# A change to a kernel

A Trainium2 kernel in Tile. Each change is traced through the code before it is run; then its result is given, and at the end why.

## The inputs

From the reference program:

~~~python
D_MODEL = 1024
BATCH = 1
SEQ = 1024
DEPTH = 1
DEC_BATCH = 1
DEC_SEQ = 32
PAST_LEN = 2048
CHUNK = 64
A_HEADS = 16
A_KV_HEADS = 2
A_HEAD_DIM = 64
A_GROUP = A_HEADS // A_KV_HEADS
WINDOW = 128
WIN_CHUNKS = WINDOW // CHUNK
A_Q_W = A_HEADS * A_HEAD_DIM
A_KV_W = A_KV_HEADS * A_HEAD_DIM
NUM_BUCKETS = 32
MAX_DISTANCE = 128
B_HEADS = 8
B_KEY_DIM = 128
B_VAL_DIM = D_MODEL // B_HEADS
B_KEY_W = B_HEADS * B_KEY_DIM
B_VAL_W = B_HEADS * B_VAL_DIM
D_FF = 2816
CONV_W = 3
PLE_DIM = 256
EPS = 1e-6
NEG_INF = -1e30
_SPLIT_SIZES = (A_Q_W, A_KV_W, A_KV_W, B_KEY_W, B_KEY_W, B_VAL_W, B_VAL_W, D_MODEL, D_MODEL)
IN_COLS = sum(_SPLIT_SIZES)
SPLIT_POINTS = tuple(int(s) for s in np.cumsum(_SPLIT_SIZES)[:-1])
kernel_name = "hybrid_swa_hgrn2_convffn_stream_step"
_drawn_inputs = setup_inputs
def setup_inputs(seed: int = 0) -> dict:
    key = jax.random.key(seed)
    ks = jax.random.split(key, 32)
    f32 = jnp.float32
    def nrm(k, shape, scale):
        return jax.random.normal(k, shape, f32) * scale
    def gain(k, shape):
        return 1.0 + 0.05 * jax.random.normal(k, shape, f32)
    w_cache = min(WINDOW, PAST_LEN)
    return {
        "x_prompt": nrm(ks[0], (BATCH, SEQ, D_MODEL), 1.0),
        "x_sample": nrm(ks[1], (DEC_BATCH, DEC_SEQ, D_MODEL), 1.0),
        "cache_win_k": nrm(ks[2], (DEPTH, DEC_BATCH, w_cache, A_KV_HEADS, A_HEAD_DIM), 1.0),
        "cache_win_v": nrm(ks[3], (DEPTH, DEC_BATCH, w_cache, A_KV_HEADS, A_HEAD_DIM), 1.0),
        "state_hgrn": nrm(ks[4], (DEPTH, DEC_BATCH, B_HEADS, B_KEY_DIM, B_VAL_DIM), 0.5),
        "cache_ffn_conv": nrm(ks[5], (DEPTH, DEC_BATCH, CONV_W - 1, D_FF), 1.0),
        "p_prompt": nrm(ks[6], (DEPTH, BATCH, SEQ, PLE_DIM), 1.0),
        "p_sample": nrm(ks[7], (DEPTH, DEC_BATCH, DEC_SEQ, PLE_DIM), 1.0),
        "rel_bias_table": nrm(ks[8], (NUM_BUCKETS, A_HEADS), 0.5),
        "lb_logits": nrm(ks[9], (DEPTH + 1, B_KEY_W), 0.5),
        "g_pre_mix": gain(ks[10], (DEPTH, D_MODEL)),
        "w_in": nrm(ks[11], (DEPTH, D_MODEL, IN_COLS), D_MODEL ** -0.5),
        "attn_sinks": nrm(ks[12], (DEPTH, A_HEADS), 0.5),
        "g_hgrn_out": gain(ks[13], (DEPTH, B_VAL_DIM)),
        "w_br_a": nrm(ks[14], (DEPTH, A_Q_W, D_MODEL), A_Q_W ** -0.5),
        "w_br_b": nrm(ks[15], (DEPTH, B_VAL_W, D_MODEL), B_VAL_W ** -0.5),
        "w_out": nrm(ks[16], (DEPTH, D_MODEL, D_MODEL), D_MODEL ** -0.5),
        "g_post_mix": gain(ks[17], (DEPTH, D_MODEL)),
        "g_pre_ffn": gain(ks[18], (DEPTH, D_MODEL)),
        "w_up": nrm(ks[19], (DEPTH, D_MODEL, 2 * D_FF), D_MODEL ** -0.5),
        "w_conv": nrm(ks[20], (DEPTH, CONV_W, D_FF), CONV_W ** -0.5),
        "b_conv": nrm(ks[21], (DEPTH, D_FF), 0.02),
        "w_down": nrm(ks[22], (DEPTH, D_FF, D_MODEL), D_FF ** -0.5),
        "g_post_ffn": gain(ks[23], (DEPTH, D_MODEL)),
        "w_ple": nrm(ks[24], (DEPTH, PLE_DIM, D_MODEL), PLE_DIM ** -0.5),
        "w_ple_gate": nrm(ks[25], (DEPTH, D_MODEL, D_MODEL), D_MODEL ** -0.5),
    }
def setup_inputs(seed=0):
    import zlib
    import numpy as np
    out = dict(_drawn_inputs(seed))
    spreads = {}
    factors = {'attn_sinks': 8.0, 'b_conv': 4.99}
    for name, (base, spread) in spreads.items():
        noise = np.random.default_rng([zlib.crc32(name.encode()), seed]).standard_normal(out[name].shape)
        drawn = base * np.exp(spread * noise) if base else spread * noise
        out[name] = __import__('jax').numpy.asarray(drawn.astype(out[name].dtype))
    for name, factor in factors.items():
        out[name] = (out[name] * factor).astype(out[name].dtype)
    return out
~~~

## The kernel

This version passes the check below. Parts that the changes do not touch are left out, as marked.

~~~python
from contextlib import ExitStack
import numpy as np
import concourse.bass as bass
import concourse.tile as tile
from concourse import mybir
from concourse.masks import make_identity
from concourse._compat import with_exitstack
F32 = mybir.dt.float32
F32R = mybir.dt.float32r
I32 = mybir.dt.int32
AF = mybir.ActivationFunctionType
ALU = mybir.AluOpType
# ... lines 13 to 20 left out
T = 1056
# ... lines 22 to 24 left out
H = 264
# ... lines 26 to 51 left out
):
    nc = tc.nc
    PSUM = bass.MemoryType.PSUM
    cp = ctx.enter_context(tc.tile_pool(name="cp", bufs=1, side="left"))
    wp = ctx.enter_context(tc.tile_pool(name="wp", bufs=1, side="left"))
# ... lines 57 to 63 left out
    def right(name, bufs=1):
        return tc.tile_pool(name=name, bufs=bufs, side="right", reuse_waits="tile")
    dma, gdma = nc.sync.dma_start, nc.gpsimd.dma_start
    V, S, G, E = nc.vector, nc.scalar, nc.gpsimd, nc.tensor
# ... lines 68 to 75 left out
    ones = cp.tile([P, 1], F32, name="ones")
    V.memset(ones[:], 1.0)
# ... lines 78 to 137 left out
        raws.append(raw or wp.tile([P, kt, n], F32, tag="wr", name=nm("wr"), bufs=2))
# ... lines 139 to 167 left out
    def rsqrt(pool, out, v, n, bufs=2):
# ... lines 169 to 248 left out
    with right("ap") as ap:
# ... lines 250 to 424 left out
        def h_sums(k):
            hs = [aq.tile([P, 384], F32, tag=f"hs{a}", name=nm("hs")) for a in range(4)]
            b11, b12, b21, b22 = (t[:] for t in hs)
# ... lines 428 to 431 left out
            V.tensor_tensor(b11, b11, b12, op=ALU.subtract)
            V.tensor_tensor(b12, b12, b22, op=ALU.subtract)
            V.tensor_tensor(b22, b22, b11, op=ALU.add)
            V.tensor_tensor(b21, b21, b22, op=ALU.subtract)
            for j, b in enumerate((b22, b12, b11, b21)):
# ... lines 437 to 443 left out
        with tc.tile_pool(name="np", bufs=1, side="right", reuse_waits="tile") as np_:
# ... lines 445 to 591 left out
            S.activation(first[:], ones[:], AF.Sqrt)
# ... lines 593 to 718 left out
        for i in range(8):
# ... lines 720 to 738 left out
            for j in range(9):
                at = lo_ + (hi_ - lo_) * j // 9
                small.setdefault(at, []).append(lambda i=i, j=j: scores(i, j))
                small.setdefault(at + 3, []).append(lambda i=i, j=j: turn(i, j))
                if j % 2 or j == 8:
                    js = (8,) if j == 8 else (j - 1, j)
                    small.setdefault(at + 5, []).append(lambda i=i, js=js: values(i, js))
# ... lines 746 to 827 left out
    with right("bp") as bp:
        def bt(tag, cols, bufs, dt=F32):
# ... lines 830 to 998 left out
                d["S"] = bp.tile([P, P], F32, tag="S", name=nm("S"), bufs=3)
# ... lines 1000 to 1018 left out
            new = bp.tile([P, P], F32, tag="S", name=nm("S"), bufs=3)
# ... lines 1020 to 1068 left out
        def at(m, f, *a):
            small.setdefault(m, []).append(lambda: f(*a))
# ... lines 1071 to 1073 left out
        for j, m in ((1, 0), (2, 2), (3, 3)):
            at(m, t_split_late, j)
        for h in range(8):
# ... lines 1077 to 1079 left out
            at(m0 + 11, decay, h)
            for g in range(3):
                at(m0 + 12 + 3 * g, factors, h, g)
            at(m0 + (14 if h else 16), k_turn, h, 0)
            at(m0 + (17 if h else 19), k_turn, h, 1)
            at(m1, v_turn, h, 0)
            at(m1 + 3, v_turn, h, 1)
            at(m1 + 6, k_turn, h, 2)
            at(m1 + 8, v_turn, h, 2)
            last = h == 7
            for j in range(9):
                t_in = m1 + 2 + (j if last else j * 3 // 2)
                at(t_in, tile_in, h, j)
                at(t_in + (1 if last else 2), tile_out, h, j)
            for g, m in enumerate((12, 13, 15) if last else (16, 18, 21)):
                at(m1 + m, group_out, h, g)
# ... lines 1096 to 1104 left out
        at(len(pieces) - 3, back)
        at(len(pieces) - 2, more)
# ... lines 1107 to 1142 left out
        lq = ctx.enter_context(
            tc.tile_pool(name="lq", bufs=1, side="left", reuse_waits="tile"))
# ... lines 1145 to 1201 left out
    def norm_sums(pool, sq, tiles, scale):
# ... lines 1203 to 1206 left out
        for i, (c, m_) in enumerate(tiles):
            E.matmul(t[:m_, i:i + 1], sq[:, c:c + m_], ones[:], start=True, stop=True)
# ... lines 1209 to 1212 left out
        return rs
    z = [page(lq, g, [P, 8, H], "z") for g in range(4)]
    ops = [[None] * 7, [None] * 7]
    where = (("l4", "l6", "l7", "r0", "r1", "r2", "l5"), ("r3", "r5", "r6", "r7", "l0", "l1", "r4"))
    octx = ExitStack()
    foctx = ExitStack()
    fo = foctx.enter_context(right("fo"))
    rbT = fo.tile([P, T], F32, name="rbT")
    oz = octx.enter_context(right("oz"))
    sqz = [fo.tile([P, H], F32, tag=f"sqz{g}", name=nm("sqz")) for g in range(4)]
    x1q = [[None, None] for _ in range(4)]
    def z_out(c, g, b):
        S.mul(z[g][:, c, :].bitcast(F32), b[:, :H], gph[:, c:c + 1])
        if c == 0:
            S.activation(sqz[g][:], b[:, :H], AF.Square)
        else:
            sq = oz.tile([P, H], F32, tag="sq", name=nm("sq"), bufs=2)
            S.activation(sq[:], b[:, :H], AF.Square)
            V.tensor_tensor(sqz[g][:], sqz[g][:], sq[:], op=ALU.add)
    rss = {}
    def x_load(g):
        if g > 1:
            t = page(lq, g - 2, [P, 8, H], "x")[:].bitcast(F32)
            x1q[g] = [t[:, 0:4, :], t[:, 4:8, :]]
            for i in range(2):
                gdma(x1q[g][i], xt_d[:, 4 * i:4 * i + 4, H * g:H * g + H])
            return
        for i in range(2):
            x1q[g][i] = oz.tile([P, 4, H], F32, tag="x4", name=nm("x4"), bufs=3)
            gdma(x1q[g][i][:], xt_d[:, 4 * i:4 * i + 4, H * g:H * g + H])
    def sums88(t, g, sq):
        for i in range(3):
            o = t[:88, 3 * (g % 2) + i:3 * (g % 2) + i + 1]
            for k, q in enumerate(sq):
                E.matmul(o, q[:, 88 * i:88 * i + 88], ones[:], start=k == 0, stop=k == len(sq) - 1)
    def pair_norm(p, scale, t=None, late=False):
        sums = t is None
        t = t or tr_bank()
        v = fo.tile([P, 6], F32, tag="nv", name=nm("nv"), bufs=1)
        rs = fo.tile([P, 6], F32, tag="nr", name=nm("nr"), bufs=1)
        V.memset(v[:], 1.0)
        for g in (2 * p, 2 * p + 1) if sums else ():
            sums88(t, g, [sqz[g]])
        V.tensor_scalar(v[:88], t[:88, 0:6], scale, EPS, op0=ALU.mult, op1=ALU.add)
        rsqrt(fo, rs[:], v[:], 6, 1)
        def rows():
            for h in range(2):
                o = H * (2 * p + h)
                norm_rows(rs[:, 3 * h:3 * h + 3], T88, rbT[:, o:o + H])
        if sums and not late:
            rows()
        return rows
    def x1_sum(g, i):
        rb = rbT[:, H * g:H * g + H]
        zz = z[g][:, 4 * i:4 * i + 4, :].bitcast(F32)
        x = x1q[g][i]
        V.tensor_tensor(zz, zz, rb.unsqueeze(1).to_broadcast([P, 4, H]), op=ALU.mult)
        V.tensor_tensor(x[:], x[:], zz, op=ALU.add)
        gdma(x1_d[:, 4 * i:4 * i + 4, H * g:H * g + H], x[:])
    def x1_gain(g, i, ks=range(4)):
        for k in ks:
            S.mul(z[g][:, 4 * i + k, :].bitcast(F32), x1q[g][i][:, k, :], g_ffn[:, 4 * i + k:4 * i + k + 1])
    def x1_part(g):
        for i in range(2):
            x1_sum(g, i)
            x1_gain(g, i)
    def x1_squares(g):
        for i in range(2):
            x = x1q[g][i]
            S.activation(x[:], x[:], AF.Square)
            V.tensor_tensor(x[:, 0:2, :], x[:, 0:2, :], x[:, 2:4, :], op=ALU.add)
            if i == 0:
                sqz[g] = fo.tile([P, H], F32, tag=f"sqz{g}", name=nm("sq1"))
                V.tensor_tensor(sqz[g][:], x[:, 0, :], x[:, 1, :], op=ALU.add)
            else:
                V.tensor_tensor(x[:, 0, :], x[:, 0, :], x[:, 1, :], op=ALU.add)
                V.tensor_tensor(sqz[g][:], sqz[g][:], x[:, 0, :], op=ALU.add)
    def x1_square(g, i):
        x = x1q[g][i]
        S.activation(x, x, AF.Square)
# ... lines 1293 to 1298 stand in the diff
    def op_part(p, j, src):
        at = where[p][j]
        t = ops[p][j] = page(lq if at[0] == "l" else rp, at[1], [P, 2, 4, H], "op")
        S.copy(t[:, 0], src)
        V.tensor_tensor(t[:, 1], src, t[:, 0].bitcast(F32), op=ALU.subtract)
    def build_ops(p):
        def part(j, src):
            op_part(p, j, src)
        q0, q1 = z[2 * p], z[2 * p + 1]
        b11, b21 = q0[:, 0:4, :].bitcast(F32), q0[:, 4:8, :].bitcast(F32)
        b12, b22 = q1[:, 0:4, :].bitcast(F32), q1[:, 4:8, :].bitcast(F32)
        part(0, b11)
        V.tensor_tensor(b11, b11, b12, op=ALU.subtract)
        V.tensor_tensor(b12, b12, b22, op=ALU.subtract)
        yield
        part(6, b22)
        V.tensor_tensor(b22, b22, b11, op=ALU.add)
        part(1, b22)
        yield
        part(2, b21)
        V.tensor_tensor(b21, b21, b22, op=ALU.subtract)
        part(3, b12)
        yield
        part(4, b11)
        yield
        part(5, b21)
        yield
    ple_w, pT = [], {}
    def p_load(g):
        pool, tag = (oz, "pc") if g < 2 else (wp, "wr")
        xs = pool.tile([P, 2, 2, H], F32R, tag=tag, name=nm("pc"), bufs=2)
        dma(xs[:].bitcast(F32), pc_d[g][:])
        pT[g] = xs
    def ple_product(g, beside):
        xs = pT.pop(g)
        for c in range(8):
            if c % 4 == 0:
                t = oz.tile([P, 4, H], F32, tag="x4", name=nm("ple"), bufs=3)
            if c % 2 == 0:
                b = pf.tile([P, 2, 512], F32, tag="st", name=nm("st"), bufs=3)
            product(b[:, c % 2, :H], ple_w[c // 4], slice((c % 4) * P, (c % 4 + 1) * P),
                    [xs[:, 0, k, :] for k in range(2)], [xs[:, 1, k, :] for k in range(2)],
                    ((0, 0), (1, 1)))
            if c % 2:
                S.copy(t[:, c % 4 - 1:c % 4 + 1, :], b[:, :, :H])
            if c % 4 == 3:
                gdma(ple_d[:, c - 3:c + 1, H * g:H * g + H], t[:])
            for f in beside.pop(8 * g + c, ()):
                f()
    raw_w, ready_w = {}, []
    def unit_raw(u):
        pool, tag = (wp, "wr") if u % 2 == 0 else (fp, "wx")
        t = []
        for h in (0, DFF):
            t.append(pool.tile([P, KT, P], F32, tag=tag, name=nm("wu"), bufs=2))
            dma(t[-1][:], rows_cols(w_up, 0, h + u * P, P, KT)[0])
        raw_w[u] = t
    def unit_parts(u, s1, place, out):
        f1, f2 = raw_w.pop(u)
        a11, a12, a21, a22 = f1[:, 0:4, :], f1[:, 4:8, :], f2[:, 0:4, :], f2[:, 4:8, :]
        def parts(i, src):
            t = place(i)
            S.copy(t[:, 0], src)
            V.tensor_tensor(t[:, 1], src, t[:, 0].bitcast(F32), op=ALU.subtract)
            out(i, t)
        adder = V if u < 1 else G
        parts(0, a11)
        adder.tensor_tensor(s1, a21, a22, op=ALU.add)
        adder.tensor_tensor(a21, a11, a21, op=ALU.add)
        adder.tensor_tensor(a11, a11, s1, op=ALU.add)
        yield
        parts(1, a11)
        yield
        parts(2, a12)
        adder.tensor_tensor(a12, a12, a11, op=ALU.add)
        yield
        for i, src in enumerate((a21, s1, a22, a12)):
            parts(3 + i, src)
            yield
    def part_tile(i=0):
        return wp.tile([P, 2, 4, P], F32R, tag="wb", name=nm("wt"), bufs=8)
# ... lines 1380 to 1382 left out
        bufs = [page(lq, 6 + i, [P, 2, 2, 4, P], "pw") for i in range(2)]
# ... lines 1384 to 1421 left out
            if i == 3 and u + 1 < NF:
                unit_raw(u + 1)
            n_parts[0] += 1
    early = early_parts()
    for p in range(2):
        for c in range(8):
            if p and c == 5:
                load_ple()
            w = next_w(2)
            for g in (2 * p, 2 * p + 1):
                z_out(c, g, block(w, ALL, Ra[g], Rb[g], KS, H))
                if p == 0 and (c, g) != (0, 0):
                    next(early, None)
            if p == 0:
                if c == 6:
                    x_load(0)
                continue
            if c == 0:
                pair_norm(0, 0.25 / D)
                x1_part(0)
            if c == 1:
                x1_squares(0)
                x_load(1)
                x1_part(1)
                op0 = build_ops(0)
            if 2 <= c < 6:
                next(op0)
            if c == 4:
                x1_squares(1)
                p_load(0)
                p_load(1)
            if c == 6:
                for _ in op0:
                    pass
                x_load(2)
                x_load(3)
                p_load(2)
                p_load(3)
    qctx.close()
    qctx = ExitStack()
    pf = qctx.enter_context(tc.tile_pool(name="pf", bufs=1, space=PSUM, reuse_waits="tile"))
    for i in range(4):
        load_part(i)
    t = tr_bank()
    v = fo.tile([P, 12], F32, tag="nv", name="nv2", bufs=1)
    rs = fo.tile([P, 12], F32, tag="nr", name="nr2", bufs=1)
    V.memset(v[:], 1.0)
    for g in (0, 1):
        sums88(t[:, 6:12], g, [sqz[g]])
    for g in (2, 3):
        sums88(t, g, [sqz[g]])
    for a, sc in ((0, 0.25 / D), (6, 1.0 / D)):
        V.tensor_scalar(v[:88, a:a + 6], t[:88, a:a + 6], sc, EPS, op0=ALU.mult, op1=ALU.add)
    rsqrt(fo, rs[:], v[:], 12, 1)
    def rows(p):
        for h in range(2):
            o, a = H * (2 * p + h), 6 * (1 - p) + 3 * h
            norm_rows(rs[:, a:a + 3], T88, rbT[:, o:o + H])
    beside = {}
    def at(m, f, *a, on=()):
        def run():
            with behind(*on):
                f(*a)
        beside.setdefault(m, []).append(run)
    def minus(a, b):
        V.tensor_tensor(a, a, b, op=ALU.subtract)
    def q_rows(g, i):
        return z[g][:, 4 * i:4 * i + 4, :].bitcast(F32)
    b11, b21, b12, b22 = q_rows(2, 0), q_rows(2, 1), q_rows(3, 0), q_rows(3, 1)
    at(6, rows, 1, on=(E,))
    at(9, rows, 0, on=(E,))
    for n, (g, i) in enumerate(((2, 0), (2, 1), (3, 0), (3, 1))):
        at(7, x1_sum, g, i)
        for h in range(2):
            at((11, 13, 17, 19)[n] + h, x1_gain, g, i, (2 * h, 2 * h + 1), on=(S,))
    at(15, op_part, 1, 0, b11, on=(S,))
    at(16, op_part, 1, 2, b21, on=(S,))
    at(18, minus, b11, b12)
    at(21, op_part, 1, 6, b22, on=(S,))
    at(21, minus, b12, b22)
# ... lines 1502 to 1508 stand in the diff
    octx.close()
    fctx = ExitStack()
    fp = fctx.enter_context(right("fp"))
    us0 = fp.tile([P, T + 2], F32, tag="a", name="us0", bufs=2)[:, 0:T]
    Sp = page(lq, 3, [P, 4, 2, H], "Sp")
    s1c, U2, nU3, t12 = (Sp[:, i].bitcast(F32) for i in range(4))
    rb4 = rbT[:].rearrange("p (a h c) -> p a h c", a=2, h=2)
    def ff_tail(f, ab, u):
        w0, w1, w2 = (cvec[:, j * NF + f:j * NF + f + 1] for j in range(3))
        bc = cvec[:, 3 * NF + f:3 * NF + f + 1]
        n = T + 2
        a = fp.tile([P, T + 2], F32, tag="a", name=nm("a"), bufs=2)
        V.tensor_copy(tails[:, 0, :, f], ab[:, 1024:1026])
        V.tensor_copy(tails[:, 1, :, f], ab[:, 1058:1060])
        with behind(V):
            V.tensor_copy(ab[:, 1026:1028], cach[:].rearrange("p (j f) -> p j f", j=2)[:, :, f])
        S.activation(a[:], ab[:, 0:n], AF.Identity, scale=w0, bias=bc)
        V.scalar_tensor_tensor(a[:], ab[:, 1:1 + n], w1, a[:], op0=ALU.mult, op1=ALU.add)
        V.scalar_tensor_tensor(a[:], ab[:, 2:2 + n], w2, a[:], op0=ALU.mult, op1=ALU.add)
        S.activation(a[:], a[:], AF.Gelu_apprx_tanh)
        V.tensor_tensor(u, u, rbT[:], op=ALU.mult)
        V.tensor_tensor(u[:, 0:1024], a[:, 0:1024], u[:, 0:1024], op=ALU.mult)
        V.tensor_tensor(u[:, 1024:T], a[:, 1026:1058], u[:, 1024:T], op=ALU.mult)
        dma(act_d[f][:], u)
    def last_ops(n):
        if n == 0:
            unit_raw(1)
        if n < 3:
            load_part(4 + n)
        with behind(S, V):
# ... lines 1539 to 1548 stand in the diff
        ab = fp.tile([P, 4 + T], F32, tag="ab", name=nm("ab"), bufs=2)
        G.memset(ab[:, 0:2], 0.0)
        us = us0 if u == 0 else Up[:, u % 2, :].bitcast(F32)
        us4 = us.rearrange("p (a h c) -> p a h c", a=2, h=2)
        w = {}
        def mults(i, t, first, ps):
            n = 7 * u + i
            if i not in w:
                w[i] = ready_w[n]
            for p in ps:
                for k in range(4):
                    wh, wl = w[i][:, 0, k, :], w[i][:, 1, k, :]
                    xh, xl = ops[p][i][:, 0, k, :], ops[p][i][:, 1, k, :]
                    o = t[:, p, 0:H]
                    E.matmul(o, wh, xh, start=first and k == 0, stop=False, skip_group_check=True)
                    E.matmul(o, wh, xl, start=False, stop=False, skip_group_check=True)
                    E.matmul(o, wl, xh, start=False, stop=k == 3, skip_group_check=True)
        def v(t, ps):
            return t[:, ps[0]:ps[-1] + 1, 0:H]
        def after(i, ps):
            x, y, zz = v(X, ps), v(Y, ps), v(Z, ps)
            sl = slice(ps[0], ps[-1] + 1)
            if i == 0:
                S.copy(s1c[:, sl], x)
            elif i == 1:
                V.tensor_tensor(U2[:, sl], s1c[:, sl], y, op=ALU.subtract)
            elif i == 2:
                V.tensor_tensor(ab[:, 2:2 + T].rearrange("p (a h c) -> p a h c", a=2, h=2)[:, sl, 0, :],
                                x, rb4[:, sl, 0, :], op=ALU.mult)
            elif i == 3:
                V.tensor_tensor(nU3[:, sl], y, s1c[:, sl], op=ALU.subtract)
            elif i == 4:
                V.tensor_tensor(us4[:, sl, 1, :], nU3[:, sl], zz, op=ALU.subtract)
            elif i == 5:
                V.tensor_tensor(us4[:, sl, 0, :], y, s1c[:, sl], op=ALU.subtract)
            elif i == 7:
                S.copy(t12[:, sl], zz)
            elif i == 8:
                V.tensor_tensor(nU3[:, sl], nU3[:, sl], t12[:, sl], op=ALU.add)
            else:
                V.tensor_tensor(t12[:, sl], U2[:, sl], zz, op=ALU.add)
        def done():
            V.tensor_tensor(ab[:, 2:2 + T].rearrange("p (a h c) -> p a h c", a=2, h=2)[:, :, 1, 0:232],
                            t12[:, :, 0:232], rb4[:, :, 1, 0:232], op=ALU.mult)
            for p, o in ((0, 2 + 496), (1, 2 + 1026)):
                V.tensor_tensor(ab[:, o:o + 32], t12[:, p, 232:H], rb4[:, p, 1, 232:H], op=ALU.mult)
            ff_tail(u, ab, us)
        order = ((0, X, True, (0,)), (1, Y, True, (1,)), (2, X, False, (2,)), (3, Y, False, (3,)),
                 (4, Z, True, (4,)), (5, Y, False, (5,)), (6, Z, False, (6,)))
        first_ = order[:2] + ((2, X, False, ()),) + order[3:6] + ((6, Z, False, (2, 6)),)
        early = ((0, X, True, (0,)), (6, Z, True, (7,)), (2, X, False, ()), (1, Y, True, (1,)),
                 (3, Y, False, (3, 8)), (4, Z, False, (4, 6)), (5, Y, False, (2, 5)))
        for ps, steps in (((0,), first_), ((1,), early)) if u == 0 else (((0, 1), order),):
            for n, (i, t, first, then) in enumerate(steps):
                if u:
                    prepare(7 * u + n + AHEAD)
                elif ps == (1,):
                    with behind(S, V):
                        prepare(n + AHEAD + 2)
                mults(i, t, first, ps)
                if ps == (1,) and n == 1:
                    with behind(E):
                        x1_t.append(pair_norm(1, 1.0 / D, late=True))
                if ps == (1,) and n == 4:
                    with behind(E):
                        x1_t[0]()
                for a in then:
                    with behind(*((V,) if ps == (0,) and a == 2 else ())):
                        after(a, ps)
                if u == 0 and ps == (0,):
                    last_ops(n)
        done()
    Up = None
    for u in range(NF):
        if u == 1:
            Up = page(lq, 2, [P, 2, T], "Up")
        if u == NF - 1:
            limit[0] = len(plan)
            load_raw()
            load_raw()
# ... lines 1629 to 1671 left out
    def x2_rows(g):
# ... lines 1673 to 1677 left out
        elif g == 1:
# ... lines 1679 to 1801 left out
~~~

## The check

Each version is built for the chip and then run in the instruction-level simulator with its race detector on. The run must end, and the outputs must be finite and agree with the reference within bounds. A version can fail by a data race, a semaphore race, a deadlock, NaN or inf, wrong values, a read of memory that it has not written, or a refusal by the build. The simulator fills memory that was never written with NaN and refuses most reads of bytes that still belong to an earlier tile. Tile gives a tile its slot at its first write; tiles of one tag take their slots in the order in which the code first writes them, while other ready work may be reordered; a deadlock over slots is found when the kernel is built.

## Change 1, to the kernel above

~~~diff
--- before.py
+++ after.py
@@ -1293,6 +1293,8 @@
     def x1_add(g):
         a, b = x1q[g]
         V.tensor_tensor(a, a, b, op=ALU.add)
+    def x1_fold(g):
+        a, b = x1q[g]
         V.tensor_tensor(a[:, 0:2, :], a[:, 0:2, :], a[:, 2:4, :], op=ALU.add)
         sqz[g] = fo.tile([P, H], F32, tag=f"sqz{g}", name=nm("sq1"))
         V.tensor_tensor(sqz[g][:], a[:, 0, :], a[:, 1, :], op=ALU.add)
@@ -1502,7 +1504,6 @@
     at(21, lambda: V.tensor_tensor(b22, b22, b11, op=ALU.add))
     at(23, op_part, 1, 1, b22, on=(S,))
     at(23, minus, b21, b22)
-    at(25, op_part, 1, 3, b12, on=(S,))
     for g in range(4):
         ple_product(g, beside)
     assert not beside
@@ -1539,10 +1540,16 @@
             if n < 2:
                 for i in range(2):
                     x1_square(2 + n, i)
-            elif n < 4:
-                x1_add(n)
-            elif n < 6:
-                op_part(1, n, (b11, b21)[n - 4])
+            elif n == 2:
+                x1_add(2)
+            elif n == 3:
+                x1_fold(2)
+                x1_add(3)
+                S.activation(us0[:, 0:1], ones[:], AF.Gelu_apprx_tanh)
+            else:
+                if n == 4:
+                    x1_fold(3)
+                op_part(1, n if n < 6 else 3, (b11, b21, b12)[n - 4])
     x1_t = []
     def up_unit(u):
         X, Y, Z = (pf.tile([P, 2, 512], F32, tag="st", name=nm("st"), bufs=3) for _ in range(3))
~~~

### Trace

1. The hunks in order.
 - Hunk 1: `x1_add` keeps only the whole-tile add of `b` into `a`. A new `x1_fold` holds the half add, the allocation of `sqz{g}` and its write.
 - Hunk 2: `at(25, op_part, 1, 3, b12, on=(S,))` leaves the PLE phase.
 - Hunk 3: `last_ops` gets `x1_add(2)` at n = 2. At n = 3 it gets `x1_fold(2)`, `x1_add(3)` and a one-column Gelu into `us0`. At n = 4 it gets `x1_fold(3)`. Then `op_part(1, 4/5/3, b11/b21/b12)` runs at n = 4, 5, 6. Tags touched: `sqz2`, `sqz3`, `a`, the pages of ops 3, 4, 5, and reads of `z[2]`, `z[3]`.

2. Trip count of `last_ops`. `first_` has 2 + 1 + 3 + 1 = 7 steps, so n runs 0..6. At n = 6 the expression `n if n < 6 else 3` gives 3, and `(b11, b21, b12)[2]` gives b12. Each of ops 4, 5 and 3 is built exactly once. The indices are right.

3. Is `ops[1][3]` still None when it is used? With ps = (0,), `mults` reads only `ops[0]`. Column 1 starts in the following `early` pass, whose fifth entry `(3, Y, False, (3, 8))` is the first to read `ops[1][3]`. The Python assignment has been made at n = 6 of the first pass. This closes.

4. The split fold. For g = 2: squares at n = 0, add at n = 2, fold at n = 3. For g = 3: squares at n = 1, add at n = 3, fold at n = 4. Both folds read `a` after the add, and the only reader of the new sums, `pair_norm(1, 1.0 / D, late=True)`, is traced in the second pass. The allocation expression is unchanged and the old `sqz` was read by `sums88` before PLE. The values match the old order.

5. Pages of ops 4 and 5. `where[1]` is ("r3","r5","r6","r7","l0","l1","r4"), so op 4 takes l0 and op 5 takes l1. `x_load` put x1q[2] on l0 and x1q[3] on l1. The last access of x1q[2] is `x1_fold(2)` at n = 3, before op 4 at n = 4. The last access of x1q[3] is `x1_fold(3)` at n = 4, before op 5 at n = 5. The order inside each tag holds.

6. The Gelu into `us0[:, 0:1]`. Input `ones` is [P, 1] F32 in SBUF, filled by `V.memset(ones[:], 1.0)`; the output is one F32 column in SBUF, legal for ScalarE. Column 0 is later overwritten by `after(5, (0,))`, which writes `us4[:, 0:1, 0, :]`. In `first_` that is also n = 5, after n = 3. `us0` is still the first written tile of tag `a`, ahead of the `a` in `ff_tail`. This only moves a table load: the Trainium skill's ScalarE page says a switch of table sets is a load of about 2.7 µs. No wrong value results.

7. Page of op 3. It goes to r7, the page it took before at beat 25. `rp` must be live, because ops 0, 1, 2 and 6 of the same row stay in its pages and are read by every unit. The output tile raises no new question.

8. Source of op 3. `b12` is `q_rows(3, 0)`, that is `z[3][:, 0:4, :]`, and `z = [page(lq, g, [P, 8, H], "z") ...]` puts z[3] on page l3. The question is who takes l3 next. The line is `Sp = page(lq, 3, [P, 4, 2, H], "Sp")`, with `s1c, U2, nU3, t12` its four parts. So Sp takes the page of z[3], and its first write requires every access of z[3] to be finished.

9. Before the change, accesses of z[3] ended at beat 25: b22 at 21 and 23, b12 at 25. All were traced before unit 0. After it, the first write of Sp is `S.copy(s1c[:, sl], x)` in `after(0, (0,))` at n = 0, while z[3] is still read at n = 6 by both lines of `op_part`: `S.copy(t[:, 0], src)` and the V subtract. The trace now has the new tile of l3 written six steps ahead of the old tile's last read.

10. Could this be stale data rather than a wait? Sp gets its slot only at its first write, and z[3] is released only after all its accessors, the late reads included. The `S.copy` into s1c is therefore held; it does not overwrite b12. That excludes wrong values, a race and a refused read as the first event.

11. Can op 3 overtake the held copy? Other ready work may be reordered. Its inputs are final at beat 21 (`minus, b12, b22`) and nothing in it reads PSUM or Sp, so data alone would let it pass. But `last_ops` runs its block in `with behind(S, V):`, which names engines. The body of `behind` is left out. Its name and per-engine arguments fit an order edge that queues the block's S and V instructions after those already traced on those engines.

12. The chain under that reading. At n = 0, `after(0, (0,))` traces the S copy into s1c, then `last_ops(0)` traces `x1_square(2, i)` on S behind it. The S instructions that follow are x1_square(3) at n = 1, the Gelu at n = 3, op 4's copy, op 5's copy, and op 3's copy at n = 6, each behind the earlier S work. So op 3's S copy waits for the S copy into s1c, which waits for l3, which waits for op 3's S copy. V adds a second loop: `U2` at n = 1 reads s1c, and op 3's V subtract is queued behind it.

13. A limit on step 12: `load_part(4 + n)` is called just before the block and its body is left out. If it traced S work, the anchor could differ on S. The V loop of step 12 would remain through `V.tensor_tensor(U2[:, sl], s1c[:, sl], y, ...)` at n = 1, unless V work were also traced there. From n = 3 on, `load_part` is not called, while V work reading s1c continues: `nU3` at n = 3 and `us4` at n = 5 both come before the n = 6 block.

14. Weighing. Index order, folds, Gelu and pages l0, l1, r7 close. The remaining fault is page l3: Sp's first write precedes in order the last read of z[3], and the `behind(S, V)` placement takes away the reordering that could resolve it. The forecast is a slot deadlock found at build. The one reservation is that `behind` might only lower priority, in which case op 3 could slip ahead and the version would pass.

Verdict before the run: it deadlocks (chance of passing: 17 in 100).

### Result

The version deadlocked.

~~~text
DeadlockException: Deadlock detected!
Tile Sp_2377_14907 (needed by I-14925, InstTensorCopy from kernel.py::1579) is waiting for a slot of tag 'pg3' of pool 'lq' (bufs=1); all of that tag's slots are held by z_2197_13365.
Tile wu_2440_15651 (needed by I-15652, InstDMACopy from kernel.py::1356) is waiting for a slot of tag 'wr' of pool 'wp' (bufs=2); all of that tag's slots are held by wu_2404_15152, wu_2405_15154.
Tile ab_2423_15421 (needed by I-15422, InstMemset from kernel.py::1557) is waiting for a slot of tag 'ab' of pool 'fp' (bufs=2); all of that tag's slots are held by ab_2381_14911, ab_2412_15206.
Tile wu_2425_15426 (needed by I-15427, InstDMACopy from kernel.py::1356) is waiting for a slot of tag 'wx' of pool 'fp' (bufs=2); all of that tag's slots are held by wu_2382_14926, wu_2383_14928.
If the tiles on a line above must be live at the same time, raise bufs= for their tag or give some of them another tag.
  line 1806, in kernel: nc = build([(n, a.shape) for n, a in named.items()])
  line 1799, in build: with tile.TileContext(nc) as tc:
~~~

## Trying a fix

Steps 8 to 12 found this fault: tag 'pg3' of pool 'lq' is page l3, z_2197_13365 is z[3], and I-14925 is the held first write of Sp_2377_14907. Op 3 must read b12 before that write; beat 25 does so, with its output on r7 as before.

~~~diff
--- before.py
+++ after.py
@@ -1505,4 +1505,5 @@
     at(23, op_part, 1, 1, b22, on=(S,))
     at(23, minus, b21, b22)
+    at(25, op_part, 1, 3, b12, on=(S,))
     for g in range(4):
         ple_product(g, beside)
@@ -1547,8 +1548,8 @@
                 x1_add(3)
                 S.activation(us0[:, 0:1], ones[:], AF.Gelu_apprx_tanh)
-            else:
+            elif n < 6:
                 if n == 4:
                     x1_fold(3)
-                op_part(1, n if n < 6 else 3, (b11, b21, b12)[n - 4])
+                op_part(1, n, (b11, b21)[n - 4])
     x1_t = []
     def up_unit(u):
~~~

All reads of z[3] again precede Sp, and op 3 is still built once, on r7. Ops 4 and 5 read z[2] on l2, whose next tile Up comes only at u == 1. The split folds stay ahead of ops 4 and 5 on l0 and l1. What remains new is the early Gelu write to us0, which keeps its turn in tag a and is overwritten at n = 5. The wu and ab waits should be consequences; a hidden second fault is the remaining risk. Chance of passing: 92 in 100.

The patched version passed the check.

The run confirms that with op 3 back at beat 25 the cycle is gone and the split folds and early Gelu pass beside it; it does not prove either of them alone, and the patched version was not run on a chip. The patch cures the fault. It gives up one part of the change, the late op 3. A call after the PLE loop and before unit 0 might also serve; that was not tried.

## Why change 1 failed

The stated check and the message give the rule: a tile gets its slot at its first write, and the one slot of a page tag with bufs=1 is free only after the old tile's last access. Before the change, `at(25, op_part, 1, 3, b12, on=(S,))` was the last access of `z[3]` and was traced before unit 0, so Sp's first write had nothing later to wait for. The change traces that access at n = 6, after Sp's first write. The message shows that write waiting for the slot of `z[3]`. That the late read waited in turn for work behind Sp's write is inferred from the deadlock and from the name and arguments of `behind`, whose body is left out.

On a chip. The build stops while the instructions are being ordered, so no program exists and nothing reaches a chip.

On a chip. The build stops while the instructions are being ordered, so no program exists and nothing reaches a chip.

The trace in hindsight. Steps 8 and 9 decided it, and they hold. Steps 11 and 12 guessed what `behind` does, since its body is left out. The deadlock settles the reservation of step 14 that op 3 might slip ahead: it did not. Step 13's doubt, whether `load_part` traces S work, stays open, and the message does not name the edge that held op 3. The patched version keeps the split folds and the Gelu, which fits the closings of steps 4 and 6.

To carry over. When a read is moved later in a kernel with single-slot page tags, find which tile next takes the page of the operand it reads, and check that the moved read does not wait, through data, a slot or an order edge, for that tile's first write. A read traced before that write is safe in this respect unless it waits through a slot for that write. One traced after it is safe only if the scheduler is free to run it first, and a block that queues its instructions behind other work can take that freedom away.
